# A change to a kernel

A Trainium2 kernel in raw Bass. Each change is traced through the code before it is run; then its result is given, and at the end why.

## The inputs

From the reference program:

~~~python
D_MODEL = 1024
BATCH = 1
SEQ = 256
DEPTH = 1
CONV_CH = 512
CONV_WIDTH = 31
N_HEADS = 8
HEAD_DIM = 64
ATTN_W = N_HEADS * HEAD_DIM
MOBA_BLOCK = 256
MOBA_TOPK = 3
Q_CHUNK = 128
N_EXPERTS = 32
TOP_K = 4
D_FF = D_MODEL
SWIGLU_LIMIT = 7.0
SWIGLU_ALPHA = 1.702
MOE_ROWS = 256
N_IN = 2 * CONV_CH + 3 * ATTN_W + 2 * D_MODEL
EPS = 1e-6
kernel_name = "hybrid_conformer_moba_moe_block"
_drawn_inputs = setup_inputs
def setup_inputs(seed: int = 0) -> dict:
    key = jax.random.key(seed)
    ks = jax.random.split(key, 20)
    L, D, C, A, E, F = DEPTH, D_MODEL, CONV_CH, ATTN_W, N_EXPERTS, D_FF
    n = jax.random.normal
    f32 = jnp.float32
    return {
        "x": n(ks[0], (BATCH, SEQ, D), f32),
        "norm1_g": 1.0 + 0.01 * n(ks[1], (L, D), f32),
        "w_in": n(ks[2], (L, D, N_IN), f32) * D ** -0.5,
        "b_gates": 0.01 * n(ks[3], (L, 2 * D), f32),
        "conv_dw": n(ks[4], (L, CONV_WIDTH, C), f32) * CONV_WIDTH ** -0.5,
        "conv_dw_b": 0.01 * n(ks[5], (L, C), f32),
        "conv_ln_g": 1.0 + 0.01 * n(ks[6], (L, C), f32),
        "conv_ln_b": 0.01 * n(ks[7], (L, C), f32),
        "w_conv_out": n(ks[8], (L, C, D), f32) * C ** -0.5,
        "q_norm_g": 1.0 + 0.01 * n(ks[9], (L, HEAD_DIM), f32),
        "k_norm_g": 1.0 + 0.01 * n(ks[10], (L, HEAD_DIM), f32),
        "w_attn_out": n(ks[11], (L, A, D), f32) * A ** -0.5,
        "w_out": n(ks[12], (L, D, D), f32) * D ** -0.5,
        "norm2_g": 1.0 + 0.01 * n(ks[13], (L, D), f32),
        "w_router": n(ks[14], (L, D, E), f32) * D ** -0.5,
        "b_router": 0.01 * n(ks[15], (L, E), f32),
        "w_up_gate": n(ks[16], (L, E, D, 2 * F), f32) * D ** -0.5,
        "b_up_gate": 0.01 * n(ks[17], (L, E, 2 * F), f32),
        "w_down": n(ks[18], (L, E, F, D), f32) * F ** -0.5,
        "b_down": 0.01 * n(ks[19], (L, E, D), f32),
    }
def setup_inputs(seed=0):
    import zlib
    import numpy as np
    out = dict(_drawn_inputs(seed))
    spreads = {}
    factors = {'norm1_g': 2.987,
     'b_gates': 8.0,
     'conv_dw_b': 8.72,
     'conv_ln_g': 68.217,
     'conv_ln_b': 76.35,
     'q_norm_g': 22.674,
     'k_norm_g': 8.0,
     'b_router': 10.332,
     'b_up_gate': 25.768,
     'b_down': 95.153,
     'norm2_g': 12.052}
    for name, (base, spread) in spreads.items():
        noise = np.random.default_rng([zlib.crc32(name.encode()), seed]).standard_normal(out[name].shape)
        drawn = base * np.exp(spread * noise) if base else spread * noise
        out[name] = __import__('jax').numpy.asarray(drawn.astype(out[name].dtype))
    for name, factor in factors.items():
        out[name] = (out[name] * factor).astype(out[name].dtype)
    return out
~~~

## The kernel

This version passes the check below. Parts that the changes do not touch are left out, as marked.

~~~python
import concourse.bass as bass
from concourse import mybir
from contextlib import ExitStack
F32 = mybir.dt.float32
F32R = mybir.dt.float32r
I32 = mybir.dt.int32
U32 = mybir.dt.uint32
ALU = mybir.AluOpType
ACT = mybir.ActivationFunctionType
AX = mybir.AxisListType
P = 128
T = 256
MT = T // P
D = 1024
KD = D // P
# ... lines 16 to 20 left out
E = 32
TOPK = 4
# ... lines 23 to 26 left out
SLOTS = 32
REP = P // SLOTS
WIDE = 64
MAX_TILES = T // SLOTS
ITEMS = TOPK * T // SLOTS + E
T_FIRST, T_EXPERT, T_TILE, T_ORDER = 0, E + 1, E + 1 + ITEMS, E + 1 + 2 * ITEMS
T_LEAD = T_ORDER + E
TABLE = T_LEAD + 1
# ... lines 35 to 41 left out
LARGEST = 3e38
def hybrid_block(nc, x, norm1_g, w_in, b_gates, conv_dw, conv_dw_b, conv_ln_g, conv_ln_b, w_conv_out,
# ... lines 44 to 46 left out
    with ctx:
        def sb(name, shape, dt=F32):
            return ctx.enter_context(nc.sbuf_tensor(name, shape, dt))
# ... lines 50 to 62 left out
        REG_H = sb("reg_h", [P, 2048])
        REG_M = sb("reg_m", [P, 1280])
        REG_R = sb("reg_r", [P, 1152])
# ... lines 66 to 96 left out
        hx = REG_H[:, :].rearrange("p (m d) -> p m d", m=MT)
        uT = REG_U.rearrange("p (k t) -> p k t", k=KD)
        mixT = uT
        u2T = uT
        def features(m):
            return hx[:, m, :].rearrange("t (f k) -> t k f", k=KD)
        rows = REG_R[0:30, 512:640]
# ... lines 104 to 111 stand in the diff
        actT = REG_R[:, 896:1152].rearrange("p (r s) -> p r s", r=KD)
        XT = REG_R[:, 0:KD * SLOTS].rearrange("p (k s) -> p k s", k=KD)
        hot = REG_R[:, 512:512 + MT * SLOTS].rearrange("p (m s) -> p m s", m=MT)
        hotg = REG_R[:, 640:896].rearrange("p (m s) -> p m s", m=MT)
        outs = UP_EVEN[:, 0:2048].rearrange("p (m d) -> p m d", m=MT)
        bdown = REG_M[0:2 * E, 768:1280]
        gT = sb("gates_t", [2 * E, T])
        wr = REG_M[:, 0:KD * E].rearrange("p (k e) -> p k e", k=KD)
# ... lines 120 to 126 stand in the diff
        dwT = REG_M[:, 256:256 + KC * TAPS].rearrange("p (c w) -> p c w", c=KC)
        epst = sb("epst", [P, 1])
        st = sb("st", [P, 24])
        ssqk = sb("ssqk", [P, 2 * MT * HEADS])
        rqk = sb("rqk", [P, 2 * MT * HEADS])
        steep = sb("steep", [P, MT * HEADS])
        mx = sb("mx", [P, 2, 2])
        nmx = sb("nmx", [P, 2, 2])
# ... lines 135 to 144 stand in the diff
        pos = sb("pos", [P, MT, E])
        steps_over = REG_M[0:E, 548:548 + MAX_TILES]
        wide = REG_M[0:E, 556:556 + 1]
        key = REG_M[0:E, 557:557 + 4]
        turn = REG_M[0:E, 561:561 + 1]
        before = REG_M[0:E, 562:562 + E]
        at_turn = REG_M[0:E, 594:594 + E + 1]
        exp_col = REG_M[0:E, 630:630 + 3]
        by_turn = REG_M[0:E, 627:627 + 2]
        later = REG_M[0:E, 629:629 + 1]
        cum = sb("cum", [1, TABLE], I32)
        pick = sb("pick", [P, E])
# ... lines 157 to 159 left out
        bup = sb("bup", [P, 512])
        sel = sb("sel", [P, P])
        ys = sb("ys", [P, 2, 512], F32R)
        hotT = sb("hotT", [P, MT, P], F32R)
        bgc = par[:, 0:16]
        dwb, lng, lnb = par[:, 16:20], par[:, 20:24], par[:, 24:28]
        qg, kg = par[:, 28:29], par[:, 29:30]
        bank = [ctx.enter_context(nc.psum_tensor(f"bank{i}", [P, 512], F32)) for i in range(8)]
        UP, ROWS, GA, YB = bank[0:4]
        GT = ROWS[2 * E:4 * E, T:2 * T]
        def up_columns(a, k, q):
# ... lines 171 to 176 stand in the diff
            return [sem(n) for n in names.split()]
        par_in, g1_in, small_in, bup_in, bdown_in, out_sem = sems("par_in g1_in small_in bup_in bdown_in out_sem")
        x_in = [sem(f"x_in{m}") for m in range(MT)]
        half_in = [[sem(f"half_in{s}_{b}") for b in range(2)] for s in range(2)]
        first_half_used = sem("first_half_used")
# ... lines 182 to 187 left out
        pool_const, expert_const = sems("pool_const expert_const")
        act_step, dve_step, pool_step = sems("act_step dve_step pool_step")
        bank_full = [sem(f"bank_full{i}") for i in range(4)]
        bank_free = [sem(f"bank_free{i}") for i in range(4)]
        ssx, rstd_ready, rstd_row, u_ready, par_full, par_ready = sems("ssx rstd_ready rstd_row u_ready par_full par_ready")
        w_hi_ready, w_lo_ready, u_hi_ready, u_lo_ready = sems("w_hi_ready w_lo_ready u_hi_ready u_lo_ready")
        mix_hi, mix_lo, cv_hi, cv_lo, o_hi = sems("mix_hi mix_lo cv_hi cv_lo o_hi")
        q_copied, qk_std, rqk_ready, qk_scaled, qkT_full, qkT_ready = sems("q_copied qk_std rqk_ready qk_scaled qkT_full qkT_ready")
        s_full, nmx_ready, exp_done, rsm_ready = sems("s_full nmx_ready exp_done rsm_ready")
        p_scaled, t_full, t_read, pv_done, o_read = sems("p_scaled t_full t_read pv_done o_read")
        a_ready, cv_done, csum_ready, norm_ready, cT_ready = sems("a_ready cv_done csum_ready norm_ready cT_ready")
# ... lines 199 to 205 stand in the diff
        up_done = [sem(f"up_done{c}") for c in range(UPS)]
        down_left = sem("down_left")
        down_done = [sem(f"down_done{c}") for c in range(DOWNS)]
        clip_ready, lin_ready, sigm_ready, act_ready, actT_ready = sems("clip_ready lin_ready sigm_ready act_ready actT_ready")
        y_high, y_ready, moe_step = sems("y_high y_ready moe_step")
        out_first, out_second = sems("out_first out_second")
# ... lines 212 to 243 left out
        U_OUT = U_CONV + 4
        U_U2T = U_OUT + 4
        U_LOG = U_U2T + 4
        U_TAB = U_LOG + 1
# ... lines 248 to 255 left out
        def full(eng, u):
            eng.wait_ge(bank_full[u % 4], u // 4 + 1)
        def freed(eng, u):
            eng.wait_ge(bank_free[u % 4], u // 4 + 1)
# ... lines 260 to 273 left out
        def _(sp):
# ... lines 275 to 303 left out
            for r, src in ((28, q_norm_g), (29, k_norm_g)):
                sp.dma_start(rows[r:r + 1, :].rearrange("r (h d) -> r h d", h=2),
                             src.rearrange("(r h d) -> r h d", r=1, h=1).to_broadcast([1, 2, HD])).then_inc(par_in, 16)
# ... lines 307 to 312 left out
            for i in range(3, CONV_W):
                for b in range(2):
                    load_half(i, b)
                if i == 5:
                    for q in range(4):
                        sp.dma_start(bup[q * E:(q + 1) * E, :].rearrange("e (g f) -> e g f", g=2),
                                     b_up_gate.rearrange("e (g h f) -> e g h f", g=2, h=4)[:, :, q, :]).then_inc(bup_in, 16)
# ... lines 320 to 339 left out
                load_down(0, b, 1 + b, 0)
            half_used(sp, OUT_W + 1, 0)
            load_up_rows(0, 0, 1, 0)
            load_down(0, 2, 3, 0)
            used(sp, OUT_W + 1)
# ... lines 345 to 351 stand in the diff
            def items_before(t):
                return sp.value_load(cum[0:1, bass.ds(t + T_FIRST, 1)], min_val=1, max_val=ITEMS - 1)
            def fetch_up(a, e, items):
                n = UPK * 2 * FF
                for c in range(UPS):
                    sp.wait_ge(up_done[c], items)
                    sp.dma_start(up_part(a, c, n), w_up_gate[bass.ds(e, 1), :, :].rearrange("e (p k) n -> p (e k n)", k=KD)[:, n * c:n * c + n]
                                 ).then_inc(up_in[a][c], 16)
            def fetch_up_sooner(a, e, items):
                n = 2 * FF
                for first, end, c, done in ((0, 1, 0, up_row[0]), (1, 2, 0, up_row[1]), (2, 4, 0, up_done[0]),
                                            (4, 6, 1, up_done[1]), (6, 8, 1, up_done[1])):
                    sp.wait_ge(done, items)
# ... lines 365 to 396 left out
            sp.wait_ge(lead_ready, 1)
# ... lines 398 to 402 left out
            sp.wait_ge(cum_ready, 1)
# ... lines 404 to 414 left out
        def _(pool):
            nc.gpsimd.memset(ones[:], 1.0).then_inc(pool_step, 1)
            nc.gpsimd.memset(epst[:], EPS).then_inc(pool_step, 1)
            pool.wait_ge(pool_step, 2)
            nc.gpsimd.affine_select(out=ident[:], in_=ones[:], compare_op=ALU.is_equal, fill=0.0,
# ... lines 420 to 426 stand in the diff
            nc.gpsimd.iota(dist[:, P:3 * P], [[-1, T]], base=P, channel_multiplier=1,
                           allow_small_or_imprecise_dtypes=True).then_inc(pool_step, 1)
            pool.wait_ge(pool_step, 4)
            nc.gpsimd.affine_select(out=dist[:, 0:P], in_=dist[:, 0:P], compare_op=ALU.is_ge, fill=FAR,
                                    base=0, pattern=[[-1, P]], channel_multiplier=1).then_inc(pool_const, 1)
            nc.gpsimd.affine_select(out=dist[:, P:3 * P], in_=dist[:, P:3 * P], compare_op=ALU.is_ge, fill=FAR,
                                    base=P, pattern=[[-1, T]], channel_multiplier=1).then_inc(pool_const, 1)
            nc.gpsimd.memset(hp, 0.0).then_inc(pool_const, 1)
            for h in range(HEADS):
                nc.gpsimd.memset(steep[:].rearrange("p (m h) -> p m h", m=MT)[:, :, h:h + 1], -2.0 ** (8.0 * (h + 1) / HEADS)).then_inc(slopes_set, 1)
            nc.gpsimd.iota(exp_col[:, 1:2], [[0, 1]], base=0, channel_multiplier=1,
                           allow_small_or_imprecise_dtypes=True).then_inc(expert_const, 1)
            nc.gpsimd.iota(exp_col[:, 2:3], [[0, 1]], base=0, channel_multiplier=-1,
                           allow_small_or_imprecise_dtypes=True).then_inc(expert_const, 1)
            pool.wait_ge(expert_const, 2)
            nc.gpsimd.tensor_scalar(later[:], exp_col[:, 1:2], 2.0, None, ALU.is_ge).then_inc(expert_const, 1)
            nc.gpsimd.memset(steps_over[:], 1.0).then_inc(expert_const, 1)
            nc.gpsimd.memset(quarter_of[:], 0.0).then_inc(pool_step, 1)
            pool.wait_ge(pool_step, 5)
            for q in range(4):
                pool.wait_ge(pool_const, 6 + 2 * q)
                nc.gpsimd.tensor_copy(pick[q * E:(q + 1) * E, :], ident[0:E, 0:E]).then_inc(pool_const, 1)
# ... lines 449 to 458 stand in the diff
            def step(ins):
                steps[0] += 1
                ins.then_inc(act_step, 1)
                act.wait_ge(act_step, steps[0])
            act.dma_start(g1c[:], norm1_g.rearrange("(p k) -> p k", k=KD)).then_inc(g1_in, 16)
            for r, src, n in ((16, conv_dw_b, 4), (20, conv_ln_g, 4), (24, conv_ln_b, 4)):
                act.dma_start(rows[r:r + n, :], src.rearrange("(r c) -> r c", c=P)).then_inc(par_in, 16)
            act.dma_start(g2c[:], norm2_g.rearrange("(p k) -> p k", k=KD)).then_inc(par_in, 16)
            act.wait_ge(pool_const, 1)
# ... lines 468 to 471 left out
            nc.scalar.activation(st[:, 2:4], st[:, 0:2], ACT.Sqrt, bias=epst[:], scale=1.0 / D).then_inc(ssx, 1)
            act.dma_start(brt[:], b_router.partition_broadcast(P)).then_inc(small_in, 16)
            act.dma_start(wr[:], w_router.rearrange("(p k) n -> p k n", k=KD)).then_inc(small_in, 16)
# ... lines 475 to 492 left out
            nc.scalar.activation(aT[:, 2:4, :], bank[(U_G + 1) % 4][:].rearrange("p (a b) -> p a b", a=2),
                                 ACT.Identity).then_inc(bank_free[(U_G + 1) % 4], 1)
            for b in range(2):
                weights_high(2, b)
            for b in range(2):
                u = U_G + 2 + b
                full(act, u)
                nc.scalar.activation(sq[:, 2 * b:2 * b + 2, :], bank[u % 4][:].rearrange("p (a b) -> p a b", a=2),
                                     ACT.Sigmoid).then_inc(bank_free[u % 4], 1)
            for b in range(2):
                weights_high(3, b)
            for i, t in enumerate((qn, kn)):
                for m in range(MT):
# ... lines 506 to 513 left out
                    ins.then_inc(bank_free[u % 4], 1)
                    freed(act, u)
                    weights_high(4 + i, m)
            nc.scalar.activation(rqk[:], ssqk[:], ACT.Sqrt, bias=epst[:], scale=1.0 / HD).then_inc(qk_std, 1)
# ... lines 518 to 529 left out
            for i in range(16):
# ... lines 531 to 538 left out
                if 0 <= h < HEADS:
                    act.wait_ge(nmx_ready, 2 * h + 2)
                    s = sc[h % 3]
                    nc.scalar.activation(s[:, 0:P], s[:, 0:P], ACT.Exp, bias=nmx[:, h % 2, 0:1], scale=-1.0,
                                         accum_out=sm[:, h % 2, 0:1]).then_inc(exp_done, 1)
                    nc.scalar.activation(s[:, P:3 * P], s[:, P:3 * P], ACT.Exp, bias=nmx[:, h % 2, 1:2], scale=-1.0,
                                         accum_out=sm[:, h % 2, 1:2]).then_inc(exp_done, 1)
# ... lines 546 to 559 left out
                if 0 <= c < KC and not odd:
                    act.wait_ge(pv_done, 2 * c + 2)
                    nc.scalar.activation(ao_r[0][:, c, :], O_BANK[:, 0:T], ACT.Identity).then_inc(o_hi, 1)
# ... lines 563 to 577 left out
            nc.scalar.activation(st[:, 8:10], VAR_BANK[:, 0:MT], ACT.Sqrt, bias=epst[:], scale=1.0 / CC).then_inc(conv_std, 1)
            for c in range(KC):
                if c % 2 == 0:
                    act.wait_ge(norm_ready, c // 2 + 1)
                nc.scalar.activation(cv[:, c, :], xc[:, c, :], ACT.Silu, bias=lnb[:, c:c + 1], scale=lng[:, c:c + 1]).then_inc(cT_ready, 1)
# ... lines 583 to 598 left out
            for m in range(MT):
                freed(act, U_OUT + m)
                step(nc.scalar.activation(junk2[:, 0:512], hx[:, m, 0:512], ACT.Square, accum_out=st[:, 22 + m:23 + m]))
            step(nc.scalar.activation(st[:, 20:22], st[:, 22:24], ACT.Identity, bias=epst[:], scale=1.0 / D))
            for m in range(MT):
                freed(act, U_OUT + 2 + m)
                step(nc.scalar.activation(junk2[:, 512:1024], hx[:, m, 512:1024], ACT.Square, accum_out=st[:, 12 + m:13 + m]))
                nc.scalar.activation(st[:, 14 + m:15 + m], st[:, 12 + m:13 + m], ACT.Sqrt, bias=st[:, 20 + m:21 + m], scale=1.0 / D).then_inc(std2, 1)
# ... lines 607 to 615 stand in the diff
            for half in range(2):
                act.dma_start(bdown[half * E:(half + 1) * E, :], b_down[:, 512 * half:512 * half + 512]).then_inc(bdown_in, 16)
            items = act.value_load(cum[0:1, E:E + 1], min_val=1, max_val=ITEMS - 1)
            with act.Fori(0, items) as n:
                act.wait_ge(clip_ready, n + 1)
                nc.scalar.activation(ACT_B, ACT_A, ACT.Sigmoid, scale=ALPHA).then_inc(sigm_ready, 1)
                act.wait_ge(hotT_ready, n + 2)
                act.wait_ge(scattered, n + 1)
                for half, done in enumerate((down_left, down_done[DOWNS - 1])):
                    act.wait_ge(done, n + 1)
                    r = slice(half * 64, half * 64 + 64)
                    nc.scalar.activation(ys[0:64, half, :], YB[r, :], ACT.Identity, scale=gslot[r, :]).then_inc(y_high, 1)
            for half, done in enumerate((scattered_left, scattered)):
                act.wait_ge(done, items + 1)
                nc.scalar.activation(outs[:, 0, 512 * half:512 * half + 512], acc[half][:], ACT.Identity).then_inc(out_first, 1)
# ... lines 631 to 633 left out
        def _(dve):
            steps = [0]
            def done(ins):
                steps[0] += 1
                ins.then_inc(dve_step, 1)
                return steps[0]
            def step(ins):
                dve.wait_ge(dve_step, done(ins))
            nc.vector.memset(ys[:].bitcast(F32), 0.0).then_inc(y_ready, 2)
            nc.vector.memset(hotT[:].bitcast(F32), 0.0).then_inc(hotT_ready, 1)
            dve.wait_ge(g1_in, 16)
            for b in range(4):
# ... lines 646 to 649 left out
                ins.then_inc(bank_free[u % 4], 1)
                if b == 0:
                    dve.wait_ge(ssx, 1)
                    nc.vector.reciprocal(st[:, 4:6], st[:, 2:4]).then_inc(rstd_ready, 1)
# ... lines 654 to 656 left out
            for half in range(2):
                ks = slice(4 * half, 4 * half + 4)
                nc.vector.tensor_tensor(uT[:, ks, :], xg[:, ks, :], RSTD_BANK[:, 0:T].unsqueeze(1).to_broadcast([P, 4, T]),
                                        ALU.mult).then_inc(u_ready, 1)
# ... lines 661 to 672 left out
            nc.vector.tensor_tensor(aT[:, 0:2, :], bank[U_G % 4][:].rearrange("p (a b) -> p a b", a=2),
                                    rstd_c.unsqueeze(1).to_broadcast([P, 2, T]), ALU.mult).then_inc(bank_free[U_G % 4], 1)
# ... lines 675 to 780 left out
            nc.vector.reciprocal(st[:, 10:12], st[:, 8:10]).then_inc(conv_rstd, 1)
            dve.wait_ge(rstd_full, 1)
            for b in range(2):
                nc.vector.tensor_tensor(conv_half(xc, b), conv_half(xc, b), VAR_BANK[:, T:2 * T].unsqueeze(1).to_broadcast([P, 2, T]),
                                        ALU.mult).then_inc(norm_ready, 1)
            weights_low(CONV_W, 0)
            def att_mix(b):
                u = U_ATT + b
                full(dve, u)
                nc.vector.tensor_tensor(mixT[:, 2 * b:2 * b + 2, :], bank[u % 4][:].rearrange("p (a b) -> p a b", a=2),
                                        gates[:, 8 + 2 * b:10 + 2 * b, :], ALU.mult).then_inc(bank_free[u % 4], 1)
# ... lines 792 to 801 left out
            def mix_add(b):
# ... lines 803 to 806 left out
                nc.vector.tensor_tensor(prod, bank[u % 4][:].rearrange("p (a b) -> p a b", a=2),
                                        gates[:, 2 * b:2 * b + 2, :], ALU.mult).then_inc(bank_free[u % 4], 1)
                freed(dve, u)
                freed(dve, U_ATT + b)
                nc.vector.tensor_tensor(mixT[:, 2 * b:2 * b + 2, :], mixT[:, 2 * b:2 * b + 2, :], prod, ALU.add).then_inc(mix_ready, 1)
# ... lines 812 to 823 left out
            mix_low(3)
            for b in range(2):
                weights_low(OUT_W + 1, b)
            def add_to_h(n, m):
                u = U_OUT + 2 * n + m
# ... lines 829 to 848 stand in the diff
            def build_rest(slot, e):
                for m in range(MT):
                    nc.vector.tensor_scalar(hotg[:, m, :].rearrange("p (r s) -> p r s", r=REP),
                                            slot.unsqueeze(1).to_broadcast([P, REP, SLOTS]),
                                            pos[:, m, e], None, ALU.is_equal).then_inc(rest_built, 1)
# ... lines 854 to 905 stand in the diff
                nc.vector.transpose(XT, rows[:, 0:256].rearrange("p (f k) -> p k f", k=KD)).then_inc(rows_turned, 1)
# ... lines 907 to 924 stand in the diff
            done(nc.vector.tensor_copy(cum[0:1, T_EXPERT:T_EXPERT + ITEMS], ib[0:1, 64:64 + ITEMS]))
            step(nc.vector.tensor_tensor(trow, iota[0:1, 0:ITEMS], ib[0:1, 128:128 + ITEMS], ALU.subtract))
            nc.vector.tensor_scalar(cum[0:1, T_TILE:T_TILE + ITEMS], trow, MAX_TILES - 1.0, None, ALU.min).then_inc(cum_ready, 1)
            def expert_of(n):
# ... lines 929 to 936 stand in the diff
                build_rest(slot_of(n), bass.ds(expert_of(n), 1))
                following = expert_of(n + 1)
                build_hot(slot_of(n + 1), bass.ds(following, 1))
                dve.wait_ge(up_done[0], n + 1)
                build_sel(bass.ds(following, 1))
                dve.wait_ge(up_done[UPS - 1], n + 1)
                nc.vector.tensor_scalar(ACT_A, UP[:, 0:256], LIMIT, None, ALU.min).then_inc(clip_ready, 1)
                nc.vector.tensor_scalar(ACT_C, UP[:, 256:512], LIMIT, -LIMIT, ALU.min, ALU.max).then_inc(lin_ready, 1)
                dve.wait_ge(lin_ready, n + 1)
                dve.wait_ge(clip_ready, n + 1)
                nc.vector.scalar_tensor_tensor(ACT_C, ACT_C, 1.0, ACT_A, ALU.add, ALU.mult).then_inc(moe_step, 1)
                dve.wait_ge(moe_step, 2 * n + 1)
                dve.wait_ge(sigm_ready, n + 1)
                nc.vector.tensor_tensor(ACT_A, ACT_C, ACT_B, ALU.mult).then_inc(act_ready, 1)
# ... lines 951 to 953 left out
                nc.vector.tensor_copy(hotT[:], GA[:, 0:T].rearrange("p (m t) -> p m t", m=MT)).then_inc(moe_step, 1)
                nc.vector.tensor_copy(gslot[:], GA[:, T:T + 1]).then_inc(hotT_ready, 1)
                rows_turn(n + 1, ROWS)
                rows_scale(n + 1)
                dve.wait_ge(y_ready, 2 * n + 2)
                for half in range(2):
                    r = slice(half * 64, half * 64 + 64)
                    dve.wait_ge(y_high, 2 * n + half + 1)
                    nc.vector.scalar_tensor_tensor(ys[64:P, half, :], YB[r, :], gslot[0:64, :], ys[0:64, half, :].bitcast(F32),
                                                   ALU.mult, ALU.subtract).then_inc(y_ready, 1)
            for half, done in enumerate((scattered_left, scattered)):
                dve.wait_ge(done, items + 1)
                nc.vector.tensor_copy(outs[:, 1, 512 * half:512 * half + 512], acc[2 + half][:]).then_inc(out_second, 1)
        @block.tensor
        def _(pe):
# ... lines 969 to 976 left out
            pe.wait_ge(pool_const, 1)
            for m in range(MT):
                pe.wait_ge(x_in[m], 16)
                for b in range(4):
# ... lines 981 to 983 left out
                    if m == MT - 1:
                        ins.then_inc(bank_full[(U_XT + b) % 4], 1)
# ... lines 986 to 1135 left out
            def branch(i, base, src, b, before=None, after=None):
# ... lines 1137 to 1141 left out
                for c in range(2):
# ... lines 1143 to 1145 left out
                    if c == 1:
                        ins.then_inc(bank_full[u % 4], 1)
                    elif after:
                        after()
            def conv_mean():
                pe.wait_ge(nmx_ready, 2 * HEADS)
                pe.wait_ge(csum_ready, 1)
                mm(MEAN_BANK[:, 0:T], ones[:], csum, start=True, stop=True).then_inc(mean_full, 1)
# ... lines 1154 to 1177 left out
            def transpose_h(m):
                freed(pe, U_OUT + m)
                freed(pe, U_OUT + 2 + m)
                for b in range(2):
                    u = U_U2T + 2 * m + b
                    claim(u)
                    for j in range(4):
# ... lines 1185 to 1196 stand in the diff
            split(OUT_W + 1, 1)
            out_product(OUT_W + 1, 0, 4, 8)
            out_product(OUT_W + 1, 1, 4, 6)
# ... lines 1200 to 1215 stand in the diff
                        ins = mm(o[q * SLOTS:(q + 1) * SLOTS, 0:256], hot[:, m, :], hx[:, m, 256 * q:256 * q + 256],
                                 start=(m == 0), stop=(m == MT - 1))
                ins.then_inc(gathered, 1)
            pe.wait_ge(tab_ready, 1)
            claim(U_TAB)
# ... lines 1221 to 1243 stand in the diff
            mm(o[0:E, 0:1], at_turn[:, 0:E], exp_col[:, 0:1], start=True, stop=True)
            mm(o[0:E, 1:2], at_turn[:, 0:E], exp_col[:, 2:3], start=True, stop=False)
            mm(o[0:E, 1:2], at_turn[:, 1:E + 1], exp_col[:, 1:2], start=False, stop=True)
            mm(o[0:1, 64:64 + E], exp_col[:, 1:2], at_turn[:, 0:E], start=True, stop=True).then_inc(bank_full[U_TURN % 4], 1)
            def gates_turned(m):
# ... lines 1249 to 1255 stand in the diff
            tiles, jump = by_turn[:, 0:1], by_turn[:, 1:2]
            mm(bank[U_ENDS % 4][0:E, 0:1], tri[0:E, 0:E], tiles, start=True, stop=False)
            mm(bank[U_ENDS % 4][0:E, 0:1], ident[0:E, 0:E], tiles, start=False, stop=True).then_inc(bank_full[U_ENDS % 4], 1)
            gates_turned(1).then_inc(gt_full, 1)
            pe.wait_ge(order_ready, 1)
# ... lines 1261 to 1264 left out
            mm(ib[0:1, 128:128 + ITEMS], tiles, past, start=True, stop=True).then_inc(bank_full[U_ITEMS % 4], 1)
            def scatter(n):
                for half, done in enumerate((scattered_left, scattered)):
                    pe.wait_ge(y_ready, 2 * n + 1 + half)
                    for m in range(MT):
                        ins = mm(acc[2 * m + half][:], hotT[:, m, :], ys[:, half, :], start=False, stop=False, skip_group_check=True)
                    ins.then_inc(done, 1)
# ... lines 1272 to 1277 left out
            def tile(n, a, pair, first=False, last=False):
# ... lines 1279 to 1291 left out
                pe.wait_ge(hotT_ready, n + 1)
# ... lines 1293 to 1297 left out
                mm(GA[:, T:T + 1], hotg[:, 1, :], gcur[:, 1:2], start=False, stop=True).then_inc(hotT_full, 1)
                pe.wait_ge(hot_built, MT * n + 2 * MT)
# ... lines 1300 to 1323 left out
            def tiles_of(e, a, pair, last=False):
                first = pe.value_load(cum[0:1, bass.ds(e, 1)], min_val=0, max_val=ITEMS - 1)
                end = pe.value_load(cum[0:1, bass.ds(e + 1, 1)], min_val=1, max_val=ITEMS - 1)
                with pe.Fori(first, end) as n:
                    tile(n, a, pair, last=last)
            end = pe.alloc_register("first_end")
            with pe.Fori(0, end) as n:
                tile(n, 0, 0, first=True)
# ... lines 1332 to 1337 stand in the diff
                    r = slice(half * E, half * E + E)
                    mm(acc[2 * m + half][:], gT[r, m * P:(m + 1) * P], bdown[r, :], start=False, stop=False, skip_group_check=True)
            with pe.Fori(1, E // 2 - 1) as pair:
                for a in range(2):
                    tiles_of(pe.snap(2 * pair + a), a, pair)
# ... lines 1343 to 1345 left out
            pe.wait_ge(hotT_ready, items + 1)
# ... lines 1347 to 1365 left out
~~~

## The check

Each version is built for the chip and then run in the instruction-level simulator with its race detector on. The run must end, and the outputs must be finite and agree with the reference within bounds. A version can fail by a data race, a semaphore race, a deadlock, NaN or inf, wrong values, a read of memory that it has not written, or a refusal by the build. The simulator fills memory that was never written with NaN and refuses most reads of bytes that still belong to an earlier tile.

## Change 1, to the kernel above

~~~diff
--- before.py
+++ after.py
@@ -104,8 +104,6 @@
         dwr = REG_R[0:TAPS, 0:512]
         sc = [REG_R[:, 384 * i:384 * i + 384] for i in range(3)]
         junk2 = REG_R[:, 0:1024]
-        eq = REG_R[:, 512:768].rearrange("p (m j e) -> p m j e", m=MT, j=TOPK)
-        eqg = REG_R[:, 768:1024].rearrange("p (m j e) -> p m j e", m=MT, j=TOPK)
         trow = REG_R[0:1, 1088:1088 + ITEMS]
         past = REG_R[0:E, 1024:1024 + ITEMS]
         ACT_A, ACT_B, ACT_C = [REG_M[:, 256 * i:256 * i + 256] for i in range(3)]
@@ -120,7 +118,7 @@
         ident = sb("ident", [P, P])
         tri = REG_M[:, 768:768 + P]
         ones = REG_M[:, 896:896 + P]
-        iota = sb("iota", [P, T])
+        iota = sb("iota", [P, T + 1])
         par = sb("par", [P, 30])
         g1c = sb("g1c", [P, KD])
         g2c = sb("g2c", [P, KD])
@@ -135,10 +133,11 @@
         sm = sb("sm", [P, 2, 2])
         rsm = sb("rsm", [P, 2, 2])
         brt = REG_M[:, 516:516 + E]
-        lg = REG_M[:, 380:380 + MT * E].rearrange("p (m e) -> p m e", m=MT)
-        top = REG_M[:, 633:633 + 16].rearrange("p (m j) -> p m j", m=MT)
-        topi = sb("topi", [P, MT, 8], U32)
-        topf = REG_M[:, 649:649 + 16].rearrange("p (m j) -> p m j", m=MT)
+        lg = REG_M[:, 256:256 + MT * (E + 4)].rearrange("p (m e) -> p m e", m=MT)
+        kept = REG_M[:, 665:665 + MT * (E + 4)].rearrange("p (m e) -> p m e", m=MT)
+        ev = REG_M[:, 380:380 + MT * E].rearrange("p (m e) -> p m e", m=MT)
+        parts = REG_R[:, 0:MT * P].rearrange("p (m t) -> p m t", m=MT)
+        top = REG_M[:, 633:633 + 16 * MT].rearrange("p (m a j) -> p m a j", m=MT, a=2)
         gt4 = REG_M[:, 444:444 + MT * TOPK].rearrange("p (m j) -> p m j", m=MT)
         gate = sb("gate", [P, MT, E])
         msk = REG_M[:, 452:452 + MT * E].rearrange("p (m e) -> p m e", m=MT)
@@ -171,6 +170,8 @@
             return up[a][:, k, :].rearrange("p (g f) -> p g f", g=2)[:, :, 256 * q:256 * q + 256]
         S_BANKS, T_BANK, O_BANK = bank[4:6], bank[6], bank[7]
         PAR_BANK, RSTD_BANK = bank[4:6]
+        PARTS = bank[6:8]
+        COUNTS = UP[0:E, 2 * E:2 * E + 1]
         MEAN_BANK, VAR_BANK = bank[4:6]
         acc = bank[4:8]
         def sems(names):
@@ -199,7 +200,8 @@
         slopes_set, mean_full, var_full, conv_std, conv_rstd, rstd_full = sems("slopes_set mean_full var_full conv_std conv_rstd rstd_full")
         gates_ready, mix_ready, out_half = sems("gates_ready mix_ready out_half")
         std2, rstd2, v0_ready, expg, tab_ready = sems("std2 rstd2 v0_ready expg tab_ready")
-        eqg_ready, gate_ready, wide_ready, cum_ready = sems("eqg_ready gate_ready wide_ready cum_ready")
+        parts_full, parts_copied, logits_second, counts_full, counts_read = sems("parts_full parts_copied logits_second counts_full counts_read")
+        gate_ready, wide_ready, cum_ready = sems("gate_ready wide_ready cum_ready")
         gt_full, gt_copied, turn_copied, lead_ready, order_ready = sems("gt_full gt_copied turn_copied lead_ready order_ready")
         hot_built, rest_built, sel_ready, gathered, rows_turned = sems("hot_built rest_built sel_ready gathered rows_turned")
         xt_ready, scattered_left, scattered, hotT_full, hotT_ready = sems("xt_ready scattered_left scattered hotT_full hotT_ready")
@@ -345,7 +347,7 @@
             load_up_rows(0, 1, 2, 0)
             load_up(0, 2, 0)
             load_down(0, 3, 4, 0)
-            full(sp, U_LOG)
+            sp.wait_ge(parts_full, MT)
             load_down(1, 0, 1, 1)
             def expert_of(t):
                 return sp.value_load(cum[0:1, bass.ds(t + T_ORDER, 1)], min_val=0, max_val=E - 1)
@@ -420,7 +422,7 @@
                                     base=0, pattern=[[-1, P]], channel_multiplier=1).then_inc(pool_const, 1)
             nc.gpsimd.affine_select(out=tri[:], in_=ones[:], compare_op=ALU.is_gt, fill=0.0,
                                     base=0, pattern=[[1, P]], channel_multiplier=-1).then_inc(pool_const, 1)
-            nc.gpsimd.iota(iota[:], [[1, T]], base=0, channel_multiplier=0,
+            nc.gpsimd.iota(iota[:], [[1, T + 1]], base=0, channel_multiplier=0,
                            allow_small_or_imprecise_dtypes=True).then_inc(pool_const, 1)
             nc.gpsimd.iota(dist[:, 0:P], [[-1, P]], base=0, channel_multiplier=1,
                            allow_small_or_imprecise_dtypes=True).then_inc(pool_step, 1)
@@ -449,10 +451,6 @@
                 pool.wait_ge(pool_const, 7 + 2 * q)
                 nc.gpsimd.memset(quarter_of[q * E:(q + 1) * E, q * SLOTS:(q + 1) * SLOTS], 1.0).then_inc(pool_const, 1)
             pool.wait_ge(pool_const, 14)
-            pool.wait_ge(eqg_ready, 1)
-            nc.gpsimd.tensor_tensor(eqg[:, :, 0:2, :], eqg[:, :, 0:2, :], eqg[:, :, 2:4, :], ALU.add).then_inc(pool_step, 1)
-            pool.wait_ge(pool_step, 6)
-            nc.gpsimd.tensor_tensor(gate[:], eqg[:, :, 0, :], eqg[:, :, 1, :], ALU.add).then_inc(gate_ready, 1)
         @block.scalar
         def _(act):
             steps = [0]
@@ -607,9 +605,10 @@
             nc.scalar.activation(mx[:, 0, 0:1], epst[:], ACT.Exp)
             act.wait_ge(v0_ready, 1)
             for m in range(MT):
-                ins = nc.scalar.activation(gt4[:, m, :], top[:, m, 0:TOPK], ACT.Exp, bias=st[:, 16 + m:17 + m],
-                                           accum_out=st[:, 18 + m:19 + m])
-            ins.then_inc(expg, 1)
+                nc.scalar.activation(gt4[:, m, :], top[:, m, 0, 0:TOPK], ACT.Exp, bias=st[:, 16 + m:17 + m],
+                                     accum_out=st[:, 18 + m:19 + m]).then_inc(expg, 1)
+            for m in range(MT):
+                nc.scalar.activation(ev[:, m, :], lg[:, m, 0:E], ACT.Exp, bias=st[:, 16 + m:17 + m]).then_inc(expg, 1)
             act.wait_ge(gt_full, 1)
             nc.scalar.activation(gT[:], GT, ACT.Identity).then_inc(gt_copied, 1)
             act.wait_ge(cum_ready, 1)
@@ -829,20 +828,6 @@
                 full(dve, u)
                 hs = hx[:, m, n * 512:(n + 1) * 512]
                 nc.vector.tensor_tensor(hs, hs, bank[u % 4][:], ALU.add).then_inc(bank_free[u % 4], 1)
-            for m in range(MT):
-                add_to_h(0, m)
-            for m in range(MT):
-                add_to_h(1, m)
-                for b in range(2):
-                    u = U_U2T + 2 * m + b
-                    full(dve, u)
-                    nc.vector.tensor_tensor(u2T[:, 4 * b:4 * b + 4, m * P:(m + 1) * P],
-                                            bank[u % 4][:].rearrange("p (a b) -> p a b", a=4),
-                                            g2c[:, 4 * b:4 * b + 4].unsqueeze(2).to_broadcast([P, 4, P]),
-                                            ALU.mult).then_inc(bank_free[u % 4], 1)
-            dve.wait_ge(std2, MT)
-            nc.vector.reciprocal(st[:, 6:8], st[:, 14:16]).then_inc(rstd2, 1)
-            dve.wait_ge(rstd2, 1)
             def build_hot(slot, e):
                 for m in range(MT):
                     nc.vector.tensor_scalar(hot[:, m, :], slot, pos[:, m, e], st[:, 6 + m:7 + m], ALU.is_equal, ALU.mult).then_inc(hot_built, 1)
@@ -854,52 +839,71 @@
                     nc.vector.tensor_scalar(gcur[:, m:m + 1], gate[:, m, e], 1.0, None, ALU.mult).then_inc(rest_built, 1)
             def build_sel(e):
                 nc.vector.tensor_scalar(sel[:], quarter_of[:], pick[:, e], None, ALU.mult).then_inc(sel_ready, 1)
+            done(nc.vector.memset(lg[:, :, E:E + 4], -LARGEST))
+            done(nc.vector.memset(top[:, :, 1, 0:4], -LARGEST))
             dve.wait_ge(pool_const, 14)
             build_sel(slice(0, 1))
+            for m in range(MT):
+                add_to_h(0, m)
+            def copy_parts(m):
+                dve.wait_ge(parts_full, m + 1)
+                nc.vector.tensor_copy(parts[:, m, :], PARTS[m][:, 0:P]).then_inc(parts_copied, 1)
+            for m in range(MT):
+                add_to_h(1, m)
+                if m == 1:
+                    dve.wait_ge(std2, 1)
+                    copy_parts(0)
+                for b in range(2):
+                    u = U_U2T + 2 * m + b
+                    full(dve, u)
+                    nc.vector.tensor_tensor(u2T[:, 4 * b:4 * b + 4, m * P:(m + 1) * P],
+                                            bank[u % 4][:].rearrange("p (a b) -> p a b", a=4),
+                                            g2c[:, 4 * b:4 * b + 4].unsqueeze(2).to_broadcast([P, 4, P]),
+                                            ALU.mult).then_inc(bank_free[u % 4], 1)
+            dve.wait_ge(std2, MT)
+            nc.vector.reciprocal(st[:, 6:8], st[:, 14:16]).then_inc(rstd2, 1)
+            dve.wait_ge(rstd2, 1)
+            dve.wait_ge(small_in, 32)
+            def biased(m, logits):
+                return nc.vector.scalar_tensor_tensor(lg[:, m, 0:E], logits, st[:, 6 + m:7 + m], brt[:], ALU.mult, ALU.add)
+            def choose(m):
+                step(nc.vector.max(top[:, m, 0, :], lg[:, m, 0:E]))
+                step(nc.vector.match_replace(kept[:, m, :], top[:, m, :, 0:4], lg[:, m, :], LARGEST))
+                nc.vector.tensor_tensor(msk[:, m, :], kept[:, m, 0:E], lg[:, m, 0:E], ALU.not_equal).then_inc(tab_ready, 1)
             full(dve, U_LOG)
-            dve.wait_ge(small_in, 32)
-            for m in range(MT):
-                ins = nc.vector.scalar_tensor_tensor(lg[:, m, :], bank[U_LOG % 4][:, m * E:(m + 1) * E], st[:, 6 + m:7 + m],
-                                                     brt[:], ALU.mult, ALU.add)
-            ins.then_inc(bank_free[U_LOG % 4], 1)
+            biased(0, bank[U_LOG % 4][:, 0:E]).then_inc(bank_free[U_LOG % 4], 1)
+            copy_parts(1)
             freed(dve, U_LOG)
-            for m in range(MT):
-                last = done(nc.vector.max(top[:, m, :], lg[:, m, :]))
-            dve.wait_ge(dve_step, last)
-            nc.vector.tensor_scalar(st[:, 16:18], top[:, :, 0], -1.0, None, ALU.mult).then_inc(v0_ready, 1)
-            for m in range(MT):
-                last = done(nc.vector.max_index(topi[:, m, :], top[:, m, :], lg[:, m, :]))
-            dve.wait_ge(dve_step, last)
-            step(nc.vector.tensor_copy(topf[:], topi[:]))
-            full_shape = [P, MT, TOPK, E]
-            step(nc.vector.tensor_tensor(eq, iota[:, 0:E].unsqueeze(1).unsqueeze(1).to_broadcast(full_shape),
-                                         topf[:, :, 0:TOPK].unsqueeze(3).to_broadcast(full_shape), ALU.is_equal))
-            nc.vector.tensor_reduce(msk[:], eq.rearrange("p m j e -> p m e j"), AX.X, ALU.add).then_inc(tab_ready, 1)
-            dve.wait_ge(expg, 1)
-            step(nc.vector.reciprocal(st[:, 18:20], st[:, 18:20]))
-            step(nc.vector.tensor_tensor(gt4[:], gt4[:], st[:, 18:20].unsqueeze(2).to_broadcast([P, MT, TOPK]), ALU.mult))
-            nc.vector.tensor_tensor(eqg, eq, gt4[:].unsqueeze(3).to_broadcast(full_shape), ALU.mult).then_inc(eqg_ready, 1)
+            choose(0)
+            dve.wait_ge(logits_second, 1)
+            step(biased(1, UP[:, 0:E]))
+            choose(1)
+            nc.vector.tensor_scalar(st[:, 16:18], top[:, :, 0, 0], -1.0, None, ALU.mult).then_inc(v0_ready, 1)
+            dve.wait_ge(counts_full, 1)
+            dve.wait_ge(expert_const, 4)
+            nc.vector.tensor_scalar(wide[:], COUNTS, float(WIDE), later[:], ALU.is_gt, ALU.mult).then_inc(wide_ready, 1)
+            slot_starts = iota[0:E, 0:T].rearrange("e (k s) -> e k s", s=SLOTS)[:, 1:MAX_TILES, 0]
+            nc.vector.tensor_scalar(steps_over[:, 1:MAX_TILES], slot_starts, COUNTS, None, ALU.is_lt).then_inc(counts_read, 1)
+            dve.wait_ge(counts_read, 1)
+            step(nc.vector.tensor_reduce(exp_col[:, 0:1], steps_over[:], AX.X, ALU.add))
             full(dve, U_TAB)
             tb = bank[U_TAB % 4]
-            cn = tb[0:E, 2 * E:2 * E + 1]
-            dve.wait_ge(expert_const, 4)
-            nc.vector.tensor_scalar(wide[:], cn, float(WIDE), later[:], ALU.is_gt, ALU.mult).then_inc(wide_ready, 1)
-            dve.wait_ge(tab_ready, 1)
-            step(nc.vector.scalar_tensor_tensor(pos[:], tb[:, 0:2 * E].rearrange("p (m e) -> p m e", m=MT), 1.0, msk[:],
-                                                ALU.add, ALU.mult))
-            step(nc.vector.tensor_scalar(pos[:], pos[:], -1.0, None, ALU.add))
-            dve.wait_ge(eqg_ready, 1)
-            build_hot(iota[:, 0:SLOTS], slice(0, 1))
-            slot_starts = iota[0:E, 0:T].rearrange("e (k s) -> e k s", s=SLOTS)[:, 1:MAX_TILES, 0]
-            nc.vector.tensor_scalar(steps_over[:, 1:MAX_TILES], slot_starts, cn, None, ALU.is_lt).then_inc(bank_free[U_TAB % 4], 1)
-            freed(dve, U_TAB)
-            step(nc.vector.tensor_reduce(exp_col[:, 0:1], steps_over[:], AX.X, ALU.add))
+            dve.wait_ge(tab_ready, MT)
+            pos_made = done(nc.vector.scalar_tensor_tensor(pos[:], tb[:, 0:2 * E].rearrange("p (m e) -> p m e", m=MT), 1.0, msk[:],
+                                                           ALU.add, ALU.mult))
             full(dve, U_WIDE)
             w = bank[U_WIDE % 4][0:E, 0:1]
             step(nc.vector.scalar_tensor_tensor(key[:, 0:1], exp_col[:, 1:2], -2.0, w, ALU.add, ALU.subtract))
             step(nc.vector.tensor_scalar(key[:, 1:2], w, float(WIDE_EVERY), WIDE_FIRST + 0.5, ALU.mult, ALU.add))
+            dve.wait_ge(wide_ready, 1)
             step(nc.vector.tensor_scalar(key[:, 2:3], key[:, 1:2], key[:, 0:1], wide[:], ALU.subtract, ALU.mult))
             nc.vector.tensor_tensor(key[:, 3:4], key[:, 2:3], key[:, 0:1], ALU.add).then_inc(bank_free[U_WIDE % 4], 1)
+            dve.wait_ge(dve_step, pos_made)
+            build_hot(iota[:, 1:1 + SLOTS], slice(0, 1))
+            dve.wait_ge(expg, 2 * MT)
+            step(nc.vector.reciprocal(st[:, 18:20], st[:, 18:20]))
+            for m in range(MT):
+                nc.vector.scalar_tensor_tensor(gate[:, m, :], ev[:, m, :], st[:, 18 + m:19 + m], msk[:, m, :], ALU.mult, ALU.mult).then_inc(gate_ready, 1)
             freed(dve, U_WIDE)
             def rows_turn(n, rows):
                 dve.wait_ge(gathered, n + 1)
@@ -907,18 +911,18 @@
             def rows_scale(n):
                 dve.wait_ge(rows_turned, n + 1)
                 nc.vector.tensor_tensor(XT, XT, g2c[:].unsqueeze(2).to_broadcast([P, KD, SLOTS]), ALU.mult).then_inc(xt_ready, 1)
-            rows_turn(0, GA)
             full(dve, U_KEYS)
             step(nc.vector.tensor_scalar(before[:], bank[U_KEYS % 4][0:E, 0:E], key[:, 3:4], None, ALU.is_lt))
             step(nc.vector.tensor_reduce(turn[:], before[:], AX.X, ALU.add))
             nc.vector.tensor_scalar(at_turn[:], iota[0:E, 0:E + 1], turn[:], None, ALU.is_equal).then_inc(bank_free[U_KEYS % 4], 1)
-            rows_scale(0)
-            nc.vector.tensor_copy(cum[0:1, T_LEAD:T_LEAD + 1], exp_col[0:1, 0:1]).then_inc(lead_ready, 1)
+            rows_turn(0, GA)
             full(dve, U_TURN)
             nc.vector.tensor_copy(by_turn[:], bank[U_TURN % 4][0:E, 0:2]).then_inc(turn_copied, 1)
             nc.vector.tensor_copy(cum[0:1, T_ORDER:T_ORDER + E], bank[U_TURN % 4][0:1, 64:64 + E]).then_inc(order_ready, 1)
             full(dve, U_ENDS)
             nc.vector.tensor_scalar(past, iota[0:E, 0:ITEMS], bank[U_ENDS % 4][0:E, 0:1], None, ALU.is_ge).then_inc(bank_free[U_ENDS % 4], 1)
+            rows_scale(0)
+            nc.vector.tensor_copy(cum[0:1, T_LEAD:T_LEAD + 1], exp_col[0:1, 0:1]).then_inc(lead_ready, 1)
             full(dve, U_ITEMS)
             ib = bank[U_ITEMS % 4]
             done(nc.vector.tensor_copy(cum[0:1, T_FIRST:T_FIRST + E + 1], ib[0:1, 0:E + 1]))
@@ -929,8 +933,8 @@
                 return dve.value_load(cum[0:1, bass.ds(n + T_EXPERT, 1)], min_val=0, max_val=E - 1)
             def slot_of(n):
                 j = dve.value_load(cum[0:1, bass.ds(n + T_TILE, 1)], min_val=0, max_val=MAX_TILES - 1)
-                return iota[:, bass.ds(j * SLOTS, SLOTS)]
-            dve.wait_ge(gate_ready, 1)
+                return iota[:, bass.ds(j * SLOTS + 1, SLOTS)]
+            dve.wait_ge(gate_ready, MT)
             dve.wait_ge(cum_ready, 1)
             items = dve.value_load(cum[0:1, E:E + 1], min_val=1, max_val=ITEMS - 1)
             with dve.Fori(0, items) as n:
@@ -1185,12 +1189,15 @@
                         k = 4 * b + j
                         ins = nc.tensor.transpose(bank[u % 4][:, j * P:(j + 1) * P], features(m)[:, k, :], ident[:])
                     ins.then_inc(bank_full[u % 4], 1)
-            def logits(m, b):
+            def logit_parts(m, b):
                 freed(pe, U_U2T + 2 * m + b)
-                for k in range(4 * b, 4 * b + 4):
-                    ins = mm(bank[U_LOG % 4][:, m * E:(m + 1) * E], u2T[:, k, m * P:(m + 1) * P], wr[:, k, :],
-                             start=(k == 0), stop=(k == KD - 1))
+                for q in range(4):
+                    k = 4 * b + q
+                    ins = mm(PARTS[m][q * E:(q + 1) * E, 0:P], wr[:, k, :], u2T[:, k, m * P:(m + 1) * P],
+                             start=(b == 0), stop=(b == 1), skip_group_check=True)
                 return ins
+            def clear(j):
+                mm(acc[j][:], hotT[:, 0, :], ys[:, 0, :], start=True, stop=False, skip_group_check=True)
             split(OUT_W + 1, 0)
             out_product(OUT_W + 1, 0, 0, 4)
             out_product(OUT_W + 1, 1, 0, 4).then_inc(out_half, 1)
@@ -1200,16 +1207,23 @@
             transpose_h(0)
             out_product(OUT_W + 1, 1, 6, 8)
             pe.wait_ge(small_in, 32)
+            logit_parts(0, 0)
+            logit_parts(0, 1).then_inc(parts_full, 1)
+            transpose_h(1)
+            pe.wait_ge(pool_const, 14)
+            pe.wait_ge(parts_copied, 1)
             claim(U_LOG)
-            logits(0, 0)
-            transpose_h(1)
-            logits(0, 1)
-            logits(1, 0)
-            logits(1, 1).then_inc(bank_full[U_LOG % 4], 1)
-            def seed(j):
-                return mm(acc[j][:], ident[:], hx[:, j // 2, j % 2 * 512:(j % 2 + 1) * 512], start=True, stop=False, skip_group_check=True)
-            for j in range(3):
-                seed(j)
+            mm(bank[U_LOG % 4][:, 0:E], parts[:, 0, :], pick[:], start=True, stop=True).then_inc(bank_full[U_LOG % 4], 1)
+            pe.wait_ge(y_ready, 2)
+            pe.wait_ge(hotT_ready, 1)
+            for j in range(2):
+                clear(j)
+            logit_parts(1, 0)
+            logit_parts(1, 1).then_inc(parts_full, 1)
+            pe.wait_ge(parts_copied, 2)
+            mm(UP[:, 0:E], parts[:, 1, :], pick[:], start=True, stop=True).then_inc(logits_second, 1)
+            for j in range(2, 4):
+                clear(j)
             def gather(o):
                 for m in range(MT):
                     for q in range(REP):
@@ -1221,23 +1235,25 @@
             tb = bank[U_TAB % 4]
             mm(tb[:, 0:E], tri[:], msk[:, 0, :], start=True, stop=True)
             mm(tb[:, E:2 * E], ones[:], msk[:, 0, :], start=True, stop=False)
-            mm(tb[:, E:2 * E], tri[:], msk[:, 1, :], start=False, stop=True)
-            mm(tb[0:E, 2 * E:2 * E + 1], msk[:, 0, :], ones[:, 0:1], start=True, stop=False)
-            mm(tb[0:E, 2 * E:2 * E + 1], msk[:, 1, :], ones[:, 0:1], start=False, stop=True).then_inc(bank_full[U_TAB % 4], 1)
+            pe.wait_ge(tab_ready, MT)
+            mm(COUNTS, msk[:, 0, :], ones[:, 0:1], start=True, stop=False)
+            mm(COUNTS, msk[:, 1, :], ones[:, 0:1], start=False, stop=True).then_inc(counts_full, 1)
+            mm(tb[:, E:2 * E], tri[:], msk[:, 1, :], start=False, stop=True).then_inc(bank_full[U_TAB % 4], 1)
             pe.wait_ge(wide_ready, 1)
             claim(U_WIDE)
             mm(bank[U_WIDE % 4][0:E, 0:1], tri[0:E, 0:E], wide[:], start=True, stop=True).then_inc(bank_full[U_WIDE % 4], 1)
-            seed(3)
-            pe.wait_ge(hot_built, MT)
-            gather(GA)
+            def bias(n):
+                pe.wait_ge(sel_ready, n + 1)
+                mm(UP[:], sel[:], bup[:], start=True, stop=False, skip_group_check=True)
+            pe.wait_ge(counts_read, 1)
+            pe.wait_ge(bup_in, 64)
+            bias(0)
             freed(pe, U_WIDE)
             claim(U_KEYS)
             mm(bank[U_KEYS % 4][0:E, 0:E], key[:, 3:4].to_broadcast([E, E]), ident[0:E, 0:E], start=True, stop=True).then_inc(bank_full[U_KEYS % 4], 1)
-            def bias(n):
-                pe.wait_ge(sel_ready, n + 1)
-                mm(UP[:], sel[:], bup[:], start=True, stop=False, skip_group_check=True)
-            pe.wait_ge(bup_in, 64)
-            bias(0)
+            freed(pe, U_LOG)
+            pe.wait_ge(hot_built, MT)
+            gather(GA)
             freed(pe, U_KEYS)
             claim(U_TURN)
             o = bank[U_TURN % 4]
@@ -1249,7 +1265,7 @@
                 for half in range(2):
                     ins = mm(GT[half * E:(half + 1) * E, m * P:(m + 1) * P], gate[:, m, :], ident[:], start=True, stop=True)
                 return ins
-            pe.wait_ge(gate_ready, 1)
+            pe.wait_ge(gate_ready, MT)
             gates_turned(0)
             pe.wait_ge(turn_copied, 1)
             claim(U_ENDS)
@@ -1332,6 +1348,8 @@
                 pe.wait_ge(cum_ready, 1)
                 pe.reg_load(end, cum[0:1, 1:2])
             tiles_of(1, 1, 0)
+            for j in range(4):
+                mm(acc[j][:], ident[:], hx[:, j // 2, j % 2 * 512:(j % 2 + 1) * 512], start=False, stop=False, skip_group_check=True)
             pe.wait_ge(bdown_in, 32)
             for m in range(MT):
                 for half in range(2):
~~~

### Trace

1. The hunks, in order.
- `eq` and `eqg` go. `iota` grows to T + 1 columns.
- `lg` moves to REG_M 256:328, `kept` is 665:737, `ev` 380:444, `top` 633:665, and `parts` is REG_R 0:256. `topi` and `topf` go.
- `PARTS` is bank[6:8]; `COUNTS` is UP[0:32, 64:65]. Semaphores `parts_full parts_copied logits_second counts_full counts_read` are new and `eqg_ready` goes.
- SP waits on `parts_full` instead of U_LOG. Pool's gate sums go.
- ACT adds the `ev` exponentials, so `expg` reaches 4.
- DVE gets a new order, `match_replace` selection, and `pos` without the -1.
- PE computes logits by quadrant, clears `acc`, and adds the residual later.

2. REG_M map: wr 0:256, lg 256:328, ev 380:444, gt4 444:452, msk 452:516, brt 516:548, steps_over 548:556, wide 556, key 557:561, turn 561, before 562:594, at_turn 594:627, by_turn 627:629, later 629, exp_col 630:633, top 633:665, kept 665:737, tri 768. These are disjoint. The early memsets hit 288:292, 324:328, 641:645 and 657:661. The first two lie over `dwT` (256:380), whose readers are conv work that precedes the second half of DVE's stream. Its last reader's line is left out.

3. Does `parts` collide with `junk2`? ACT writes `junk2[:, 0:512]` for both m with `step`, then signals `std2`. DVE has `dve.wait_ge(std2, 1)` before `copy_parts(0)`, and later squares write 512:1024 only. That wait closes it. `hot` at 512:576 is written after `dve.wait_ge(std2, MT)`.

4. Partial logits. For b=0, k=0..3 go to partitions 0, 32, 64, 96 with start; for b=1, k=4..7 add in the same quadrants. A `first_mm` clears bits only in its bank and quadrant, as the Trainium skill's PSUM page states, so the four groups do not disturb each other. Shapes: [128,32] against [128,128] gives [32,128]. Then `parts[:, m, :]` against `pick` [128,32] sums the quarters, giving [128 tokens, 32]. `pick` is covered by `pe.wait_ge(pool_const, 14)`.

5. Start-up order. PE's `logit_parts(0, 1)` needs U_U2T+1 freed, which DVE does in m=0. DVE at m=1 runs `add_to_h(1, 1)`, whose product PE issued before the parts, then waits for `parts_full` 1. PE then runs `transpose_h(1)` and waits for `parts_copied` 1; DVE continues to the m=1 products. PE's `logit_parts(1, 1)` gives `parts_full` 2, and DVE's `copy_parts(1)` follows `biased(0)`. There is no cycle here.

6. UP as scratch. `UP[:, 0:E]` is written after all four U2T units are freed and after `parts_copied` 2, which follows `biased(0)` on the strict-FIFO VectorE queue. COUNTS is written after `tab_ready` 2, hence after `biased(1)` has read UP. `bias(0)` waits for `counts_read`. The reads of `wide` and `steps_over` both precede that increment.

7. Selection. `max` gives eight values, of which four are used. `top[:, m, :, 0:4]` is [2,4], eight values: the top four and four of -3e38, matching the four pads of `lg`. Replaced entries become 3e38, so `not_equal` marks exactly four experts. `step` orders max, replace and compare; the pads are earlier ticks of the same `dve_step`. The operand is a legal multi-dimensional SBUF pattern of eight values; whether the builder asks for a flat eight is not shown.

8. Gate. `ev` = exp(v - v0) is at most 1, and the sum is over the top four. DVE waits for `expg` at 4 = 2 + 2, takes the reciprocal with `step`, and multiplies by `msk`. PE and DVE wait for `gate_ready` MT = 2. Unselected experts get exactly 0, with no inf.

9. Positions. Selected tokens hold rank + 1 and the others 0. The first tile compares with iota 1..32; a middle tile j=3 with 97..128; the last, j=7, with 225..256, columns 225:257 of 257. That is in bounds. `slot_starts` still holds 32, 64, ..., 224 against the raw count.

10. Accumulators. `clear(j)` multiplies zero by zero after `y_ready` 2 and `hotT_ready` 1, with start=True. Banks 4 and 5 are cleared first; 6 and 7 only after `parts_copied` 2. DVE overwrites `hotT` only after a later PE product. The residual uses start=False after `tiles_of(1, 1, 0)`; `hx` is still live for gathers, and the last scatter follows it. The sum is the same.

11. `tb`: the `ones` group stays open while COUNTS starts a group in UP. That would clear its bits only if U_TAB were bank 0. The visible groups before U_LOG come in twos and fours, so U_TAB = U_LOG + 1 is odd. The groups differ in bank.

12. Which increments vanished? `.then_inc(bank_free[U_TAB % 4], 1)` is gone; `pos` now increments only `dve_step`. A later `claim` or `freed` on U_TAB's bank would wait for ever. The unit numbers and `claim` are left out. U_TURN and U_ITEMS also carry no free increment, so not every unit needs one; this stays open. On data, `pos` precedes the `key` writes in DVE's FIFO, and PE's `freed(pe, U_WIDE)` comes before U_KEYS.

13. `bias(0)` now precedes `freed(pe, U_WIDE)`, and `rows_turn(0, GA)` follows the release of U_KEYS. Both need U_WIDE off UP and U_TURN off GA. The added `freed(pe, U_LOG)` before `gather(GA)` fits U_LOG in GA. The numbering is unseen, so nothing printed contradicts the placement.

14. `XT` overwrites `parts` after `gathered`, behind the PE products that read `parts`. SP's `parts_full` 2 marks the end of the u2T reads, which U_LOG marked before. The late `lead_ready` only delays SP.

15. No printed line yields a certain failure. The riskiest new access is the DVE copy into `parts` over `junk2`, closed by `dve.wait_ge(std2, 1)`. The chief remaining doubt is the missing U_TAB release, which would be a deadlock. A pass is forecast, with that reserve.

Verdict before the run: it passes the check (chance of passing: 57 in 100).

### Result

The version deadlocked.

~~~text
DeadlockException: Deadlock detected!
simulate(): machine quiescent with 22 timeline(s) still parked — deadlock:
  core 0 I-1414: parked on SemWait { wait: SyncWait { sync_type: semaphore, id: 142, ant_name: Some("bank_full3"), wait_mode: sem_ge_imm, wait_value: Some(11), wait_reg: None }, receive_overhead_ns: 7 }
  core 0 I-152: parked on SemWait { wait: SyncWait { sync_type: semaphore, id: 207, ant_name: Some("lead_ready"), wait_mode: sem_ge_imm, wait_value: Some(1), wait_reg: None }, receive_overhead_ns: 0 }
  core 0 I-2882: parked on SemWait { wait: SyncWait { sync_type: semaphore, id: 146, ant_name: Some("bank_free3"), wait_mode: sem_ge_imm, wait_value: Some(10), wait_reg: None }, receive_overhead_ns: 29 }
[cut]
~~~

## Trying a fix

Step 12 found it: nothing releases U_TAB any more. In the cut message, `bank_free3` lacks its tenth release, which fits unit 39, likely U_TAB; `bank_full3` at 11 means unit 43. SP's `lead_ready` follows. Step 13's two unguarded bank reuses are mended as well.

~~~diff
--- before.py
+++ after.py
@@ -890,6 +890,6 @@
             tb = bank[U_TAB % 4]
             dve.wait_ge(tab_ready, MT)
-            pos_made = done(nc.vector.scalar_tensor_tensor(pos[:], tb[:, 0:2 * E].rearrange("p (m e) -> p m e", m=MT), 1.0, msk[:],
-                                                           ALU.add, ALU.mult))
+            nc.vector.scalar_tensor_tensor(pos[:], tb[:, 0:2 * E].rearrange("p (m e) -> p m e", m=MT), 1.0, msk[:],
+                                           ALU.add, ALU.mult).then_inc(bank_free[U_TAB % 4], 1)
             full(dve, U_WIDE)
             w = bank[U_WIDE % 4][0:E, 0:1]
@@ -899,5 +899,5 @@
             step(nc.vector.tensor_scalar(key[:, 2:3], key[:, 1:2], key[:, 0:1], wide[:], ALU.subtract, ALU.mult))
             nc.vector.tensor_tensor(key[:, 3:4], key[:, 2:3], key[:, 0:1], ALU.add).then_inc(bank_free[U_WIDE % 4], 1)
-            dve.wait_ge(dve_step, pos_made)
+            freed(dve, U_TAB)
             build_hot(iota[:, 1:1 + SLOTS], slice(0, 1))
             dve.wait_ge(expg, 2 * MT)
@@ -1241,4 +1241,5 @@
             mm(tb[:, E:2 * E], tri[:], msk[:, 1, :], start=False, stop=True).then_inc(bank_full[U_TAB % 4], 1)
             pe.wait_ge(wide_ready, 1)
+            pe.wait_ge(counts_read, 1)
             claim(U_WIDE)
             mm(bank[U_WIDE % 4][0:E, 0:1], tri[0:E, 0:E], wide[:], start=True, stop=True).then_inc(bank_full[U_WIDE % 4], 1)
@@ -1246,14 +1247,14 @@
                 pe.wait_ge(sel_ready, n + 1)
                 mm(UP[:], sel[:], bup[:], start=True, stop=False, skip_group_check=True)
-            pe.wait_ge(counts_read, 1)
-            pe.wait_ge(bup_in, 64)
-            bias(0)
             freed(pe, U_WIDE)
             claim(U_KEYS)
             mm(bank[U_KEYS % 4][0:E, 0:E], key[:, 3:4].to_broadcast([E, E]), ident[0:E, 0:E], start=True, stop=True).then_inc(bank_full[U_KEYS % 4], 1)
+            pe.wait_ge(bup_in, 64)
+            bias(0)
             freed(pe, U_LOG)
             pe.wait_ge(hot_built, MT)
             gather(GA)
             freed(pe, U_KEYS)
+            pe.wait_ge(rows_turned, 1)
             claim(U_TURN)
             o = bank[U_TURN % 4]
~~~

The `pos` instruction is U_TAB's last reader, so its increment supplies the tenth release, and `freed(dve, U_TAB)` orders `build_hot` after it. If U_WIDE lies in UP or U_TURN in GA, the moved `bias(0)` and the waits on `counts_read` and `rows_turned` protect the earlier reads; none of them depends on a later PE instruction. Unseen unit numbers, or a race the deadlock hid, remain the risk, so a pass is likely but not sure. Chance of passing: 75 in 100.

The patched version passed the check.

The pass bears out that the restored release ends the deadlock: every other `bank_free` increment that change 1 removes comes back elsewhere in its diff, and the other hunks of the patch supply no release. That U_TAB is unit 39 rests on left-out unit numbers and on the message. The patched version was not run on a chip. The patch cures the fault but adds order that the deadlock did not call for. "Step 13's two unguarded bank reuses" is a guess at left-out unit numbers. Moving `bias(0)` gives up its earlier place. The earlier wait on `counts_read` and the new one on `rows_turned` add order on PE. No run tested these hunks alone, so the need for them is not proven.

## Why change 1 failed

The rule comes from the code: `freed` waits for `u // 4 + 1` on a cumulative counter per bank, so each unit that a later wait on that bank's count includes owes one release. Before the change the `steps_over` instruction, the last to read U_TAB's bank, gave it. A chip would hang too (not run), since the Trainium skill's page on debugging hangs names unsatisfiable semaphore waits as a cause.

The trace in hindsight. Step 12 found the lost increment and its consequence, then left it open: "U_TURN and U_ITEMS also carry no free increment, so not every unit needs one". That left room for U_TAB to be the last user of its bank. The printed code argued against it. Five units, U_WIDE, U_KEYS, U_TURN, U_ENDS and U_ITEMS, come after U_TAB over four banks, so some banks are used again, whereas U_TURN and U_ITEMS stand near the end. The numbers of these units are left out, so this made a later use of U_TAB's bank likely but did not prove it; the wait parked on `bank_free3` shows it. The old line released U_TAB explicitly, and one omission starves every later wait on that bank's count.

Step 14's "only delays SP" fails in this version, because `lead_ready` stands behind the blocked waits. Step 15 named the missing release as the chief doubt, yet forecast a pass over it. Step 13's statement that nothing printed contradicts the placement dealt with bank placement only and did not test the release. The runs showed no second fault; as the patched version also changed the order around `bias(0)` and U_TURN, its pass does not settle step 13's question.

To carry over. When a change moves the last read of a PSUM bank to another instruction, list each unit's full and free increments before and after. With a cumulative count per bank, treat a release that disappeared as a deadlock unless another instruction now gives it or nothing later waits for that bank's count to include it.
